# A change to a kernel

A Trainium2 kernel in Tile. Each change is traced through the code before it is run; then its result is given, and at the end why.

## The inputs

From the reference program:

~~~python
D_MODEL = 1024
BATCH = 1
SEQ = 256
DEPTH = 1
MEM_LEN = 256
D_MIX = D_MODEL
D_RWKV = D_MIX // 2
D_CONV = D_MIX - D_RWKV
RWKV_HEAD = 64
RWKV_HEADS = D_RWKV // RWKV_HEAD
CONV_WIDTH = 31
DECAY_LORA = 64
AAA_LORA = 64
MV_LORA = 32
GATE_LORA = 128
XA_HEADS = 4
XA_HEAD_DIM = D_MODEL // XA_HEADS
D_FF = -(-8 * D_MODEL // (3 * 256)) * 256
RMS_EPS = 1e-6
LN_EPS = 1e-5
GN_EPS = 64e-5
DECAY_SCALE = math.exp(-0.5)
N_RWKV_COLS = 3 * D_RWKV + DECAY_LORA + AAA_LORA + GATE_LORA
N_IN_FIRST = 2 * D_CONV + N_RWKV_COLS
N_IN_REST = N_IN_FIRST + MV_LORA
DEPTH_2 = 2
N_MIXERS = 2
N_A_LAYERS = (DEPTH_2 + N_MIXERS - 1) // N_MIXERS
N_B_LAYERS = DEPTH_2 // N_MIXERS
ATTN_HEAD_DIM = 128
ATTN_HEADS = D_MODEL // ATTN_HEAD_DIM
MOBA_BLOCK = 256
MOBA_TOPK = 3
Q_CHUNK = 128
ROPE_THETA = 10000.0
SSM_EXPAND = 2
SSM_D_INNER = SSM_EXPAND * D_MODEL
SSM_HEAD_DIM = 64
SSM_HEADS = SSM_D_INNER // SSM_HEAD_DIM
SSM_GROUPS = 8
SSM_HEADS_PER_GROUP = SSM_HEADS // SSM_GROUPS
def setup_inputs(seed=0):
    out = dict(first_inputs(seed))
    for name, value in second_inputs(seed + 1).items():
        if name != "x":
            out[name + "_2"] = value
    return out
def setup_inputs(seed=0):
    import zlib
    import numpy as np
    out = dict(_drawn_inputs(seed))
    spreads = {}
    factors = {'conv_ln_b': 3.551,
     'k_k': 7.281,
     'lnx_b': 4.956,
     'ffn1_norm_2': 3.38,
     'ffn2_norm_2': 3.835,
     'attn_q_norm_2': 8.0,
     'attn_k_norm_2': 8.0,
     'ssm_conv_b_2': 4.496,
     'ssm_norm_2': 8.103}
    for name, (base, spread) in spreads.items():
        noise = np.random.default_rng([zlib.crc32(name.encode()), seed]).standard_normal(out[name].shape)
        drawn = base * np.exp(spread * noise) if base else spread * noise
        out[name] = __import__('jax').numpy.asarray(drawn.astype(out[name].dtype))
    for name, factor in factors.items():
        out[name] = (out[name] * factor).astype(out[name].dtype)
    return out
~~~

## The kernel

This version passes the check below. Parts that the changes do not touch are left out, as marked.

~~~python
import math
from contextlib import ExitStack
import numpy as np
import concourse.bass as bass
import concourse.tile as tile
from concourse import mybir
F32 = mybir.dt.float32
F32R = mybir.dt.float32r
I32 = mybir.dt.int32
AF = mybir.ActivationFunctionType
ALU = mybir.AluOpType
AX = mybir.AxisListType
PSUM = bass.MemoryType.PSUM
ADD, SUB, MUL, MAX, MIN, POW = ALU.add, ALU.subtract, ALU.mult, ALU.max, ALU.min, ALU.pow
# ... lines 15 to 49 left out
    same = (p // 64) == (f // 64)
# ... lines 51 to 70 left out
def bmid(ap, n):
    return ap.unsqueeze(1).broadcast_to([ap.shape[0], n, ap.shape[1]])
def blast(ap, n):
    s = list(ap.shape)
    return ap.unsqueeze(len(s)).broadcast_to(s + [n])
# ... lines 76 to 79 left out
def _build(ctx, nc, tc, a):
    def mkpool(n, b, **k):
        return ctx.enter_context(tc.tile_pool(name=n, bufs=b, **k))
    cp = mkpool("cp", 1)
    praw = mkpool("praw", 2)
    pw = mkpool("pw", 4)
    p8 = mkpool("p8", 7)
    pr8 = mkpool("pr8", 1)
# ... lines 88 to 91 left out
    psb = mkpool("psb", 4, space=PSUM)
    mixing = ExitStack()
    psa = mixing.enter_context(tc.tile_pool(name="psu", bufs=3, space=PSUM))
    psf = mixing.enter_context(tc.tile_pool(name="psf", bufs=1, space=PSUM))
    V, S, G, PE = nc.vector, nc.scalar, nc.gpsimd, nc.tensor
# ... lines 97 to 106 left out
    def small(n):
        return pt.tile([128, n], F32, name="sm", tag="sm")
    def bank(pool=psb):
        return pool.tile([128, 2, 256], F32, name="bk", tag="bk" if pool is psb else "acc")
# ... lines 111 to 119 left out
    raw0 = praw.tile([128, 2048], F32, name="raw")
# ... lines 121 to 139 left out
    def rw(n, w):
        return row[:, ROW[n] - 512:ROW[n] - 512 + w]
# ... lines 142 to 145 left out
    def unit(src, wide=False, ahead=False, eng=None):
        nunit[0] += 1
        if wide and nunit[0] % 3 == 0:
            r = pr8.tile([128, 2048], F32, name="raw8")
        else:
            r = praw.tile([128, 2048], F32, name="raw")
        nc.sync.dma_start(r, src)
        if ahead:
            h = p8.tile([128, 2048], F32R, name="wh8", tag="s8")
            l = p8.tile([128, 2048], F32R, name="wl8", tag="s8")
            for i in range(2):
                c = slice(i * 1024, i * 1024 + 1024)
                S.copy(h[:, c], r[:, c])
                V.tensor_tensor(l[:, c], r[:, c], f(h[:, c]), SUB)
            return [h[:, 0:1024], h[:, 1024:2048]], [l[:, 0:1024], l[:, 1024:2048]]
        hs, ls = [], []
        for i in range(2):
            c = slice(i * 1024, i * 1024 + 1024)
            h = pw.tile([128, 1024], F32R, name="wh")
            S.copy(h, r[:, c])
            l = pw.tile([128, 1024], F32R, name="wl")
            (eng or V).tensor_tensor(l, r[:, c], f(h), SUB)
            hs.append(h)
            ls.append(l)
        return hs, ls
    class Unit(list):
        def __init__(self, src, ahead=False, eng=None):
            super().__init__(([], []))
            self.src, self.ahead, self.eng, self.n, self.dead = src, ahead, eng or V, 0, set()
        def load(self):
            nunit[0] += 1
            p, n = (pr8, "raw8") if nunit[0] % 3 == 0 else (praw, "raw")
            self.raw = p.tile([128, 2048], F32, name=n)
            nc.sync.dma_start(self.raw, self.src)
        def cast(self):
            c = slice(self.n * 1024, self.n * 1024 + 1024)
            if self.ahead:
                if self.n == 0:
                    self.t = p8.tile([128, 2048], F32R, name="wh8", tag="s8"), p8.tile([128, 2048], F32R, name="wl8", tag="s8")
                h, l = (t[:, c] for t in self.t)
            else:
                h, l = pw.tile([128, 1024], F32R, name="wh"), pw.tile([128, 1024], F32R, name="wl")
            S.copy(h, self.raw[:, c])
            self.eng.tensor_tensor(l, self.raw[:, c], f(h), SUB)
            self[0].append(h)
# ... lines 191 to 206 stand in the diff
            if Plan.ahead:
                return False
            Plan.ahead = 1
        elif not u.ahead:
            if Plan.live == 4:
                return False
            Plan.live += 1
        load_more()
        u.cast()
        if u.n == 2:
            Plan.at += 1
            load_more()
        return True
    def need(u, i):
        while isinstance(u, Unit) and u.n <= i:
            assert feed()
    def done(u, i):
        if isinstance(u, Unit) and i not in u.dead:
            u.dead.add(i)
            if not u.ahead:
                Plan.live -= 1
# ... lines 228 to 236 stand in the diff
        mm(bk[:, m], h[:, sl], xh[:, k], k == 0 and m == 0, False)
        mm(bk[:, m], h[:, sl], xl[:, k], False, False)
        mm(bk[:, m], l[:, sl], xh[:, k], False, k == last)
    def lin_pair(bks, us, xh, xl, k, last=7):
        for u in us:
            need(u, k // 4)
            if k % 4 == 3:
                done(u, k // 4)
        for lo_ in (False, True):
            for bk, (h, l) in zip(bks, us):
                h, l = h[k // 4], l[k // 4]
                for m in range(2):
                    sl = slice(k % 4 * 256 + m * 128, k % 4 * 256 + m * 128 + 128)
                    if lo_:
                        mm(bk[:, m], h[:, sl], xl[:, k], False, k == last)
                    else:
                        mm(bk[:, m], h[:, sl], xh[:, k], k == 0 and m == 0, False)
                        mm(bk[:, m], l[:, sl], xh[:, k], False, False)
    def linF(u, xh, xl, pool=None):
        bk = bank(pool or psb)
        for k in range(8):
            for m in range(2):
# ... lines 259 to 267 stand in the diff
            t = slice(m * 128, m * 128 + 128)
            mm(bk[:, m], xh[:, k, t], h[:, sl], k == 0 and m == 0, False)
            mm(bk[:, m], xl[:, k, t], h[:, sl], False, False)
            mm(bk[:, m], xh[:, k, t], l[:, sl], False, k == 7)
    def new_acc():
        return [bank(psa) for _ in range(4)]
    def flat(bk):
        return bk.rearrange("p a b -> p (a b)")
    def wide_step(bks, us, xh, xl, k, halves=(0, 1)):
        u, i = us[k // 4], k % 4 // 2
        need(u, i)
        if k % 2 and halves[-1]:
            done(u, i)
# ... lines 281 to 283 left out
        for th in halves:
# ... lines 285 to 288 left out
            mm(o, xl[:, k, t], h, False, k == 7)
    def down_part(acc, u, hh, hl, th, o, k, first, last):
        t, c = slice(th * 128, th * 128 + 128), slice(o * 512, o * 512 + 512)
        need(u, k)
        if th and o:
            done(u, k)
        h, l = u[0][k][:, c], u[1][k][:, c]
        bk = flat(acc[2 * th + o])
        mm(bk, hh[:, k, t], h, first and k == 0, False)
        mm(bk, hh[:, k, t], l, False, False)
        mm(bk, hl[:, k, t], h, False, last and k == 1)
# ... lines 300 to 317 stand in the diff
                    down_part(acc, v, hh, hl, th, o, k, False, True)
                fin.done(th, o)
                if th and o == 0 and fin.post is not None:
# ... lines 321 to 328 stand in the diff
        for k in range(2):
            for th in range(2):
                for o in range(2):
                    down_part(acc, u, hh, hl, th, o, k, first, False)
                    n += 1
                    if n % every == 0:
                        yield
    def run(g):
        for _ in g:
            pass
    def split(src, tag="f", hi=None, lo=None):
        hh = s2(tag, F32R) if hi is None else hi
        S.copy(hh, src)
        hl = s2(tag, F32R) if lo is None else lo
        V.tensor_tensor(hl, src, f(hh), SUB)
        return hh, hl
    def colsum(sqs, pool=psb):
        bk = bank(pool)
# ... lines 347 to 357 left out
        bk = bank(pool)
# ... lines 359 to 363 left out
    def sumsq(srcs, tag="n"):
        acc = None
        for j, src in enumerate(srcs):
# ... lines 367 to 372 left out
            acc = sq
    class Pre:
        def __init__(self, gname, gi=0):
            self.sq, self.g = [], (gname, gi)
        def step(self, j, src):
# ... lines 378 to 380 left out
            for m in range(2):
                k = 2 * j + m
                S.mul(self.xh[:, k], src[:, m], pc(gname, gi + k))
                V.scalar_tensor_tensor(self.xl[:, k], src[:, m], pc(gname, gi + k), f(self.xh[:, k]), MUL, SUB)
            sq = s2("n")
            S.activation(sq, src, AF.Square)
            if len(self.sq) == 1 and j < 3:
                G.tensor_tensor(sq, self.sq.pop(), sq, ADD)
            self.sq.append(sq)
        def r(self, pool=psb):
            return rstd(colsum(self.sq, pool), 1.0 / 1024, 1e-6)
    class PreT:
        def __init__(self, gname, gi=0):
            self.g, self.xh, self.ss = (gname, gi), None, small(4)
        def square(self, th, o, src):
            sq = s2("n")
            S.activation(flat(sq), src, AF.Square, accum_out=self.ss[:, 2 * th + o:2 * th + o + 1])
        def turn(self, xt, th, q):
            if self.xh is None:
                self.xh, self.xl = s8(F32R), s8(F32R)
            bk = flat(bank())
            for i in range(4):
                k = 4 * q + i
                PE.transpose(bk[:, i * 128:i * 128 + 128], xt[:, th, k * 128:k * 128 + 128], ident)
# ... lines 405 to 415 stand in the diff
            V.tensor_tensor(v, p[:, :, 0], p[:, :, 1], ADD)
            return rstd(v, 1.0 / 1024, 1e-6)
    class Fin:
        def __init__(self, xt, acc, nxt, post=None):
            self.xt, self.acc, self.nxt = xt, acc, nxt
            self.late = []
            if post is not None:
                self.gb = [flat(pcv.tile([128, 2, 256], F32, name="cv")) for _ in range(2)]
                for o in range(2):
                    nc.sync.dma_start(self.gb[o], a[post][o * 512:o * 512 + 512].partition_broadcast(128))
            self.post = post
# ... lines 427 to 432 stand in the diff
            if th:
                self.late.append(lambda: self.turn(1, o))
        def update(self, th, o):
            xt, c = self.xt, slice(o * 512, o * 512 + 512)
            x, y = xt[:, th, c], flat(self.acc[2 * th + o])
            if self.post is None:
                V.tensor_tensor(x, x, y, ADD)
                if self.nxt is None:
                    nc.sync.dma_start(a["out"][:, th, c], x)
                return
            if o == 0:
                self.ss = small(2)
            sq = s2("n")
            S.activation(flat(sq), y, AF.Square, accum_out=self.ss[:, o:o + 1])
            if o == 0:
                return
# ... lines 449 to 454 stand in the diff
                t = flat(s2())
                V.scalar_tensor_tensor(t, y, r, self.gb[o], MUL, MUL)
                V.tensor_tensor(x, x, t, ADD)
    def quads(xt):
        return [xt[:, 2 * j:2 * j + 2] for j in range(4)]
    def advance(gens):
        for g in list(gens):
            if next(g, "end") == "end":
                gens.remove(g)
    def lockstep(gens, fill=(), later=(), pace=1):
        gens, fill = list(gens), list(fill)
        while gens or fill:
            advance(gens)
            advance(fill)
            for _ in range(pace):
                advance(later)
    def seq(*gens):
        for g in gens:
            yield from g
    def weave(fill, chains):
# ... lines 475 to 486 stand in the diff
                    left.append((s, i, g))
                    continue
                w = next(g, "end")
                if w != "end":
# ... lines 491 to 498 stand in the diff
        for k in range(8):
            if transposed:
                linT_step(out[0], u, xh, xl, k)
            else:
                for m in range(2):
                    lin_step(out[0], u, xh, xl, k, m)
            if k % every == every - 1:
                yield
    def wide(us, out, late=(), halves=False):
        us, late = us(), list(late)
        out.extend((bank(psa), bank(psa)))
        if halves:
            for th in range(2):
                for k in range(8):
                    wide_step(out, us, xh, xl, k, (th,))
                    if k % 2:
                        if late:
                            late.pop(0)()
                        yield
            return
        for k in range(8):
            wide_step(out, us, xh, xl, k)
            yield
    load_consts("id", idt)
    nc.sync.dma_start(pk[:, 16:NPK], a["pk"][:, 16:NPK])
    pre = Pre("g0")
    pre.xh, pre.xl = xh, xl = s8(F32R), s8(F32R)
# ... lines 526 to 544 left out
    pre.sq = [pre.sq[3], pre.sq[1]]
# ... lines 546 to 548 left out
    wz = s2("c").rearrange("p a b -> p (a b)")
# ... lines 550 to 558 left out
    def mix(bk, mu0, tag="f", eng=G):
# ... lines 560 to 585 left out
    y_r = [None, None]
# ... lines 587 to 589 left out
        bk = bank(psa)
# ... lines 591 to 605 left out
        bk = bank(psf)
# ... lines 607 to 619 left out
        bk = bank(psf)
# ... lines 621 to 623 left out
        S.activation(sq, sq, AF.Exp, scale=-0.5)
# ... lines 625 to 639 left out
        bk = bank(psf)
# ... lines 641 to 652 left out
        V.tensor_tensor(bl.rearrange(p3, i=2), bb[:, :, 0:128], ps.rearrange(p3, i=2), MUL)
        G.tensor_tensor(kl.rearrange(p3, i=2), kp[:, :, 0:128], ps.rearrange(p3, i=2), MUL)
# ... lines 655 to 694 left out
    def chain(i):
# ... lines 696 to 710 left out
        bx = q4(bank())
# ... lines 712 to 717 left out
        for lv in range(6):
# ... lines 719 to 726 left out
            bx = q4(bank())
# ... lines 728 to 733 left out
            bx = h4(bank())
# ... lines 735 to 739 left out
            bx = h4(bank())
# ... lines 741 to 745 left out
        bx = q4(bank())
# ... lines 747 to 767 left out
        by = q4(bank())
# ... lines 769 to 795 left out
    hs = pr8.tile([128, 2048], F32, name="raw8")
    hp = hs[:, 0:1144].rearrange("p (i t) -> p i t", i=4)
    y_c = []
    def conv_units():
        G.memset(hp[:, :, 0:30], 0.0)
        held = []
# ... lines 802 to 826 left out
        bk = bank(psf)
# ... lines 828 to 874 left out
    def mem_v_unit(j, u, pool, late):
        mh_, ml_, rbm, rm = kv["x"]
        bk = bank(pool)
        for k in range(8):
            linT_step(bk, u, mh_, ml_, k)
            if k > 5:
                late.pop(0)()
        for h in range(2):
            S.mul(kv["v"][:, h, j * 256:j * 256 + 256], bk[:, h], rm[:, h:h + 1])
    acc = []
    def wout_units():
        acc.extend([bank(psa), bank(psa), bank(psa), bank(psf)])
        for j, y in enumerate([y_r[0], y_c[0]]):
            hl = split(y)
            yield from down_steps(acc, unit(a["wout"][2 - 2 * j]), lambda: hl, j == 0, 1)
    def consts():
        nc.sync.dma_start(wz, a["wz_"])
        load_consts("rw", p8.tile([128, 2048], F32, name="crw", tag="s8"))
# ... lines 893 to 896 left out
    PE_ONLY = {mybir.EngineType.PE}
    fill = [*mixes(0), *conv_units(), *mixes(1), mem_k(), mem_v(), wout_units()]
    with tc.manual_schedule(engines=PE_ONLY):
        weave(fill, [(9, consts()), (28, seq(front(0), back(0))), (24, mem_norm()), (59, chain(0)),
                     (59 + 7, chain(1)), (57, conv_taps()), (93, bonus(0)), (83, seq(front(1), bonus(1))),
                     (96, back(1)), (96 + 7, chain(2)), (96 + 7 + 8, chain(3))])
    km, vmf = kv["k"], kv["v"]
    xt = s8().rearrange("p a b -> p (a b)").rearrange("p (h d) -> p h d", h=2)
# ... lines 905 to 910 stand in the diff
        gu, dn = [g(0)], []
        for c in range(11):
            if c:
                dn.append(d(c - 1))
# ... lines 915 to 950 stand in the diff
        V.scalar_tensor_tensor(mx, mx, -1.0, scale_ap, MUL, MUL)
        P = s2("o")
        sm = small(2)
# ... lines 954 to 960 stand in the diff
        return P
    xh, xl = nxt.xh, nxt.xl
    oh = [None] * 4
    qb = [[] for _ in range(4)]
    r16 = small(2)
    def first_heads():
# ... lines 967 to 973 stand in the diff
    def mem_head(h):
        q = s2("c")
        S.copy(q, qb[h][0])
        yield 1
        bk = bank()
# ... lines 979 to 986 stand in the diff
                PE.transpose(bk[:, m, t * 128:t * 128 + 128], Pn[:, t, m * 128:m * 128 + 128], ident)
        Pt = s2("w")
        S.copy(Pt, bk)
        yield 3
        bk = bank()
        for d in range(2):
            for m in range(2):
                c = h * 256 + d * 128
# ... lines 995 to 1002 stand in the diff
        posf = small(2)
        V.tensor_copy(posf, pos)
# ... lines 1005 to 1009 left out
        def reduce_angle(x, period):
# ... lines 1011 to 1019 left out
            V.tensor_scalar(n, x, float(np.float32(1.0 / period)), MAGIC, MUL, ADD)
            n2 = s1()[:, 0:128]
            V.tensor_scalar(n2, n, MAGIC, None, SUB)
            for c in parts:
                y = s1()[:, 0:128]
# ... lines 1025 to 1035 stand in the diff
        S.activation(sn[:, 0:128], rr, AF.Sin)
        ab = s1()[:, 0:128]
        V.scalar_tensor_tensor(ab, rr, -1.0, rr, MUL, MAX)
# ... lines 1039 to 1047 stand in the diff
            for h in range(2):
                V.tensor_tensor(cg[:, h].rearrange("p (q t) -> p q t", q=2), bmid(sn[:, 128 + h * 64:192 + h * 64], 2), gv, MUL)
                V.tensor_tensor(sg_[:, h].rearrange("p (q t) -> p q t", q=2), bmid(sn[:, h * 64:h * 64 + 64], 2), gv, MUL)
            rope[n] = (cg, sg_)
# ... lines 1052 to 1059 stand in the diff
        late = dict(zip((1, 3) if before.post is None else (5, 7), before.late))
        xh, xl = pre.xh, pre.xl
        r = ru = None
        ts = {}
        last = []
        gu, dn = units
        def evict(c, b, th):
# ... lines 1067 to 1069 left out
            S.activation(t, b[:, 0], AF.Silu, scale=r[:, th:th + 1])
            V.scalar_tensor_tensor(t, b[:, 1], ru[:, th:th + 1], t, MUL, MUL)
        def turned(c):
# ... lines 1073 to 1076 left out
            return split(bk, "f")
        def turned_last(th):
            if not last:
                last.extend((s2("f", F32R), s2("f", F32R)))
# ... lines 1081 to 1085 left out
        for c in range(11):
            us = gu[c]
            b = bank(), bank()
            if c in (0, 10):
                for th in range(2):
# ... lines 1091 to 1099 left out
                    if c == 0 and th == 0:
                        r = pre.r()
                        ru = r
                        if post is None:
                            ru = small(2)
                            V.tensor_scalar(ru, r, 0.5, None, MUL)
                    if c and th:
                        feed()
                        feed()
                    evict(c, b[th], th)
            else:
                for k in range(8):
                    feed()
                    wide_step(b, us, xh, xl, k)
# ... lines 1114 to 1117 left out
            if 0 < c < 10:
                for _ in down_steps(acc, dn[c - 1], lambda: hl, c == 1):
                    feed()
        fin = Fin(xt, acc, nxt, post)
        def last_but_one(th):
# ... lines 1123 to 1135 stand in the diff
    xh, xl = nx.xh, nx.xl
    late_ = list(fin.late)
    def norms():
        r = nx.r()
        r2 = small(2)
        V.tensor_tensor(r2, r, r, MUL)
        norm.extend((r, r2))
# ... lines 1143 to 1148 left out
    def rope_norm(bks, n):
        with tc.high_priority():
            r, r2 = norm
            ss = small(8)
            s4 = ss.rearrange("p (h q) -> p h q", h=2)
            for h, bk in enumerate(bks):
# ... lines 1155 to 1177 left out
        bk = bank()
# ... lines 1179 to 1186 left out
    def pair(j):
# ... lines 1188 to 1190 left out
        yield from rope_norm(qk[j], both)
        qn, kn = both
        yield E0
# ... lines 1194 to 1196 left out
        yield E1
        sms = []
        for e in range(2):
# ... lines 1200 to 1203 left out
            V.tensor_tensor(sm[:, 0:384], bf[:, 0:384], C("cmask"), ADD)
            mx = small(2)
            V.tensor_reduce(mx[:, 0:1], sm[:, 0:128], AX.X, MAX)
            V.tensor_reduce(mx[:, 1:2], sm[:, 128:384], AX.X, MAX)
            V.tensor_scalar(mx, mx, -SC, None, MUL)
# ... lines 1209 to 1220 stand in the diff
                PE.transpose(bf[:, t * 128:t * 128 + 128], sms[e][:, t * 128:t * 128 + 128], ident)
            S.copy(sms[e][:, 0:384], bf[:, 0:384])
            PTs[2 * j + e] = sms[e]
            yield 1
    vb = [[] for _ in range(2)]
    vT = s8().rearrange("p (h c) t -> p h (c t)", h=2)
    def weigh(j):
        if j % 2 == 0:
            for h in range(2):
                S.mul(vT[:, h, j * 256:j * 256 + 512], flat(vb[j // 2][h]), norm[0][:, h:h + 1])
        yield 7 + j % 2 if j // 2 else 3 + j % 2
        bk = bank()
        for e in range(2):
            PT = PTs[2 * j + e]
            c = j * 256 + e * 128
            mm(bk[:, e], vT[:, 0, c:c + 128], PT[:, 0:256], e == 0, False)
# ... lines 1237 to 1257 stand in the diff
    V.tensor_scalar(na, na, -1.0, None, MUL)
    ohr = cp.tile([128, 32], F32R, name="ohr")
    V.tensor_copy(ohr, C("oneh"))
    for t in fin.late:
        t()
    xh, xl = nx.xh, nx.xl
    sv = {}
    bc = [[] for _ in range(8)]
    def first_units():
# ... lines 1267 to 1273 stand in the diff
    def steps():
        r = sv["r"]
# ... lines 1276 to 1283 left out
        sv["rb"] = rb
        yield 2
        bk = bank()
        for k in range(8):
            o = bk[0:32, 0]
            mm(o, dh[:, k], xh[:, k], k == 0, False)
            mm(o, dh[:, k], xl[:, k], False, False)
            mm(o, dl[:, k], xh[:, k], False, k == 7)
        dtF = s1()
        S.copy(dtF[0:32], bk[0:32, 0])
        yield 2
# ... lines 1295 to 1331 stand in the diff
        mm(bk[:, 0, 64:96], C("suf"), adt[:, 0:32], False, True)
        acT = sv["acT"] = cp.tile([128, 64], F32, name="acT")
        S.copy(acT, bk[:, 0, 0:64])
        dec0 = sv["dec0"] = cp.tile([128, 32], F32, name="dec0")
        S.activation(dec0, bk[:, 0, 64:96], AF.Exp)
        eac1 = sv["eac1"] = cp.tile([128, 32], F32, name="eac1")
        S.activation(eac1, bk[:, 0, 32:64], AF.Exp)
        bk = bank()
        for c in range(2):
            mm(bk[0:32, 0, c * 128:c * 128 + 128], adt[:, c * 32:c * 32 + 32], C("cum"), c == 0, True)
        ahl = sv["ahl"] = cp.tile([128, 256], F32R, name="ahl")
# ... lines 1343 to 1346 left out
        dth = cp.tile([128, 64], F32, name="dth")
        V.tensor_scalar(dth, dt, 0.5, None, MUL)
        dhf = sv["dhf"] = cp.tile([128, 32], F32, name="dhf")
        V.tensor_scalar(dhf, rw("d", 32), 0.5, None, MUL)
        rh = sv["rh"] = cp.tile([128, 2], F32, name="rh")
        V.tensor_scalar(rh, r, 0.5, None, MUL)
        rq = sv["rq"] = cp.tile([128, 2], F32, name="rq")
        V.tensor_tensor(rq, rh, rh, MUL)
        V.tensor_scalar(rq, rq, 1.0 / 256, None, MUL)
        sv["dtv"] = dth.rearrange("p (c h) -> p c h", c=2)
    def conv_unit(bk, t0):
        pb = s2raw()[:, 0:518].rearrange("p (m t) -> p m t", m=2)
        G.memset(pb[:, :, 0:3], 0.0)
        V.tensor_tensor(pb[:, :, 3:259], bk, bmid(sv["rb"], 2), MUL)
# ... lines 1361 to 1386 stand in the diff
            for e in range(2):
                hd = 4 * g + 2 * pr + e
                mm(ba[:, e], ohr[:, hd:hd + 1].broadcast_to([128, 128]), ahl, e == 0, True)
            M = s2()
            for e in range(2):
                hd = 4 * g + 2 * pr + e
                for c in range(2):
                    cs = slice(c * 128, c * 128 + 128)
                    S.activation(M[:, e, cs], ba[:, e, cs], AF.Relu, bias=acT[:, c * 32 + hd:c * 32 + hd + 1], scale=-1.0)
# ... lines 1396 to 1403 stand in the diff
        CB = s2("o")
# ... lines 1405 to 1418 stand in the diff
                PE.transpose(bk[:, c, i * 128:i * 128 + 128], xs[:, i, c * 128:c * 128 + 128], ident)
        b4 = bk.rearrange("p c (h d) -> p c h d", h=4)
        xd = s2()
# ... lines 1422 to 1436 stand in the diff
                hd = 2 * pr + e
                for c in range(2):
                    lw = Ms[pr][:, e, c * 128:c * 128 + 128]
# ... lines 1440 to 1442 left out
                    else:
                        byf = by[c].rearrange("p h d -> p (h d)")
# ... lines 1445 to 1451 stand in the diff
        V.tensor_tensor(y4[:, 1], y4[:, 1], xe, ADD)
        V.tensor_tensor(y, y, zs, MUL)
# ... lines 1454 to 1468 stand in the diff
                PE.transpose(bk[:, i, c * 128:c * 128 + 128], y[:, c, i * 128:i * 128 + 128], ident)
        if g < 4:
            hh, hl = (t[:, 2 * g:2 * g + 2] for t in ybig)
        else:
            hh, hl = s2("f", F32R), s2("f", F32R)
        for i in range(2):
# ... lines 1475 to 1494 stand in the diff
    def ta(w):
        n = w.shape[1] // 256
# ... lines 1497 to 1570 left out
~~~

## The check

Each version is built for the chip and then run in the instruction-level simulator with its race detector on. The run must end, and the outputs must be finite and agree with the reference within bounds. A version can fail by a data race, a semaphore race, a deadlock, NaN or inf, wrong values, a read of memory that it has not written, or a refusal by the build. The simulator fills memory that was never written with NaN and refuses most reads of bytes that still belong to an earlier tile. Tile gives a tile its slot at its first write; tiles of one tag take their slots in the order in which the code first writes them, while other ready work may be reordered; a deadlock over slots is found when the kernel is built. The race detector takes semaphore waits and drains, with what follows from them, as order. Queue order serves between TensorE's matmuls and transposes, except in the row-tile case below; on another engine it does not order a compute instruction's write after an earlier compute instruction's read, whatever the distance. It also counts as data races, when nothing orders them, two engines on one PSUM bank and 32-partition quadrant, reads included; two matmuls from different row tiles of one tiling mode into one bank and quadrant; and two Pool instructions in which different Q7 cores both read or both write the same 16 partitions, the cores being counted from each operand's start partition. A wait on an engine's compute instruction covers its earlier compute instructions. Most reads of SBUF or PSUM bytes last written under another tensor's name are refused, padding included.

## Change 1, to the kernel above

~~~diff
--- before.py
+++ after.py
@@ -191,16 +191,24 @@
             self[1].append(l)
             self.n += 1
     class Plan:
-        units, at, loaded, live, ahead = [], 0, 0, 0, 0
+        units, at, loaded, live, ahead, on = [], 0, 0, 0, 0, False
     def U(*args, **kw):
         Plan.units.append(Unit(*args, **kw))
         return Plan.units[-1]
+    def started(us):
+        out = []
+        for u in us:
+            out.append(Unit(None))
+            out[-1][:] = u
+            out[-1].n = 2
+        Plan.live, Plan.ahead = 2 * len(us), 0
+        return out
     def load_more():
         while Plan.loaded < min(len(Plan.units), Plan.at + 3):
             Plan.units[Plan.loaded].load()
             Plan.loaded += 1
     def feed():
-        if Plan.at == len(Plan.units):
+        if not Plan.on or Plan.at == len(Plan.units):
             return False
         u = Plan.units[Plan.at]
         if u.ahead and u.n == 0:
@@ -228,9 +236,6 @@
             elif len(u.dead) == 2:
                 Plan.ahead = 0
     def lin_step(bk, u, xh, xl, k, m, last=7):
-        need(u, k // 4)
-        if m and k % 4 == 3:
-            done(u, k // 4)
         h, l = u
         h, l = h[k // 4], l[k // 4]
         sl = slice(k % 4 * 256 + m * 128, k % 4 * 256 + m * 128 + 128)
@@ -259,9 +264,6 @@
                 lin_step(bk, u, xh, xl, k, m)
         return bk
     def linT_step(bk, u, xh, xl, k):
-        need(u, k // 4)
-        if k % 4 == 3:
-            done(u, k // 4)
         h, l = u[0][k // 4], u[1][k // 4]
         sl = slice(k % 4 * 256, k % 4 * 256 + 256)
         for m in range(2):
@@ -300,18 +302,16 @@
     def down_two(acc, u, yu, v, yv, fin):
         for th in range(2):
             hh, hl = yu(th)
-            if th:
-                feed()
             for o in range(2):
+                if not th:
+                    feed()
                 for k in range(2):
                     down_part(acc, u, hh, hl, th, o, k, False, False)
-                if not th:
-                    feed()
-            yield False
             if th and fin.post is None:
                 fin.turn(0, 0)
                 fin.turn(0, 1)
                 feed()
+                fin.squares(0)
             hh, hl = yv(th)
             for o in range(2):
                 for k in range(2):
@@ -321,8 +321,10 @@
                     fin.turn(0, 0)
                     fin.turn(0, 1)
                     feed()
-                yield False
-        feed()
+                    fin.squares(0)
+        if fin.post is None:
+            feed()
+        fin.squares(1)
     def down_steps(acc, u, yf, first, every=2):
         hh, hl = yf()
         n = 0
@@ -405,11 +407,11 @@
             t = slice(th * 128, th * 128 + 128)
             gname, gi = self.g
             with tc.high_priority():
-                for i in range(4):
-                    k, b = 4 * q + i, bk[:, i * 128:i * 128 + 128]
+                ks = [(4 * q + i, bk[:, i * 128:i * 128 + 128]) for i in range(4)]
+                for k, b in ks:
                     S.mul(self.xh[:, k, t], b, pc(gname, gi + k))
+                for k, b in ks:
                     V.scalar_tensor_tensor(self.xl[:, k, t], b, pc(gname, gi + k), f(self.xh[:, k, t]), MUL, SUB)
-            self.square(th, q, xt[:, th, q * 512:q * 512 + 512])
         def r(self):
             v = small(2)
             p = self.ss.rearrange("p (h o) -> p h o", o=2)
@@ -427,6 +429,10 @@
         def turn(self, th, q):
             if self.nxt is not None:
                 self.nxt.turn(self.xt, th, q)
+        def squares(self, th):
+            if self.nxt is not None:
+                for o in range(2):
+                    self.nxt.square(th, o, self.xt[:, th, o * 512:o * 512 + 512])
         def done(self, th, o):
             with tc.high_priority():
                 self.update(th, o)
@@ -449,6 +455,7 @@
             v = small(1)
             V.tensor_tensor(v, self.ss[:, 0:1], self.ss[:, 1:2], ADD)
             r = rstd(v, 1.0 / 1024, 1e-6, n=1)
+            feed()
             for o in range(2):
                 c = slice(o * 512, o * 512 + 512)
                 x, y = xt[:, th, c], flat(self.acc[2 * th + o])
@@ -475,12 +482,10 @@
         due, n = [(s, i, g) for i, (s, g) in enumerate(chains)], 0
         fill = list(fill)
         while due or fill:
-            w = next(fill[0], "end") if fill else False
-            if w == "end":
+            if fill and next(fill[0], "end") == "end":
                 fill.pop(0)
                 if fill:
                     continue
-                w = False
             left = []
             for s, i, g in due:
                 if s > n:
@@ -491,8 +496,6 @@
                     left.append((n + (w or 1), i, g))
             due = left
             n += 1
-            if w is not False:
-                feed()
     def pieces(u, out, transposed=False, every=2):
         u = u()
         out.append(bank(psa))
@@ -905,6 +908,21 @@
     S.dma_start(xt, a["x"])
     order = tc.manual_schedule(engines=PE_ONLY)
     order.__enter__()
+    yc = split(y_c[1])
+    yl = split(y_r[1])
+    u, v = unit(a["wout"][1]), unit(a["wout"][3])
+    um = unit(a["wkv"][7])
+    uq = unit(a["wq"][0]), unit(a["wq"][1])
+    nxt = PreT("g2")
+    fin = Fin(xt, acc, nxt, "g1r")
+    down_two(acc, u, lambda th: yc, v, lambda th: yl, fin)
+    mem_v_unit(3, um, psb, fin.late)
+    mixing.close()
+    psa = mkpool("psa", 4, space=PSUM)
+    def outs_of(n, l, get, acc):
+        acc.extend(new_acc())
+        for g in range(l - 2):
+            yield from down_steps(acc, unit(a[n][g], True), lambda: get[g], g == 0)
     def plan_ffn(wgu, wd, l):
         g = lambda c: (U(a[wgu][l * 22 + 2 * c], ahead=True), U(a[wgu][l * 22 + 2 * c + 1]))
         d = lambda c: U(a[wd][l * 11 + c])
@@ -915,36 +933,23 @@
             if c < 10:
                 gu.append(g(c + 1))
         return gu, dn + [d(10)]
-    uq = [U(a["wq"][i]) for i in range(4)]
-    uo = [U(a["wo"][i]) for i in range(4)]
     uf = [plan_ffn("wgu", "wdn", 0), plan_ffn("f1gu", "f1d", 0)]
-    uqk = [(U(a["wqk"][2 * j], ahead=True), U(a["wqk"][2 * j + 1])) for j in range(4)]
-    uv = [(U(a["wv"][2 * j]), U(a["wv"][2 * j + 1])) for j in range(2)]
-    uao = [U(a["wao"][i]) for i in range(4)]
+    uqk = U(a["wqk"][0], ahead=True), U(a["wqk"][1])
     uf += [plan_ffn("f2gu", "f2d", 0), plan_ffn("f1gu", "f1d", 1)]
-    ubc = [U(a["wxbc"][8 + i], ahead=i == 0, eng=(V, G)[i > 1 and i % 2]) for i in range(8)]
-    uxz = [(U(a["wxbc"][g]), U(a["wz"][g], eng=G)) for g in range(8)]
-    uso = [U(a["wso"][i]) for i in range(8)]
+    ubc = U(a["wxbc"][8], ahead=True), U(a["wxbc"][9])
     uf.append(plan_ffn("f2gu", "f2d", 1))
-    yc = split(y_c[1])
-    yl = split(y_r[1])
-    u, v = unit(a["wout"][1]), unit(a["wout"][3])
-    um = unit(a["wkv"][7])
-    nxt = PreT("g2")
-    fin = Fin(xt, acc, nxt, "g1r")
-    run(down_two(acc, u, lambda th: yc, v, lambda th: yl, fin))
-    mem_v_unit(3, um, psb, fin.late)
-    mixing.close()
-    psa = mkpool("psa", 4, space=PSUM)
-    rest = tc.manual_schedule(engines={mybir.EngineType.Activation, mybir.EngineType.DVE, mybir.EngineType.Pool})
-    rest.__enter__()
-    def outs_of(us, get, fins, nxt, post, acc):
-        acc.extend(new_acc())
-        l = len(us)
-        for g in range(l - 2):
-            yield from down_steps(acc, us[g], lambda: get[g], g == 0)
-        fins.append(Fin(xt, acc, nxt, post))
-        yield from down_two(acc, us[l - 2], lambda th: get[l - 2], us[l - 1], lambda th: get[l - 1], fins[0])
+    IN_ORDER = {mybir.EngineType.Activation, mybir.EngineType.DVE}
+    def stretch(n, l, get, acc, nxt, post, layers):
+        u, v = unit(a[n][l - 2], True), unit(a[n][l - 1], True)
+        with tc.manual_schedule(engines=IN_ORDER):
+            u, v = started((u, v))
+            Plan.on = True
+            fin = Fin(xt, acc, nxt, post)
+            down_two(acc, u, lambda th: get[l - 2], v, lambda th: get[l - 1], fin)
+            for units, nx, po in layers:
+                fin = ffn(units, fin.nxt, fin, nx and PreT(*nx), po)
+            Plan.on = False
+        return fin
     def softmax_T(bk, scale_ap):
         mx = small(2)
         V.tensor_reduce(mx, bk, AX.X, MAX)
@@ -954,7 +959,6 @@
         for h in range(2):
             S.activation(P[:, h], bk[:, h], AF.Exp, bias=mx[:, h:h + 1], scale=scale_ap[:, h:h + 1],
                          accum_out=sm[:, h:h + 1])
-        yield 1
         V.reciprocal(sm, sm)
         for h in range(2):
             V.tensor_scalar(P[:, h], P[:, h], sm[:, h:h + 1], None, MUL)
@@ -967,7 +971,7 @@
         qb[0].append(bank())
         qb[1].append(bank())
         for k in range(8):
-            lin_pair((qb[0][0], qb[1][0]), uq[:2], xh, xl, k)
+            lin_pair((qb[0][0], qb[1][0]), uq, xh, xl, k)
             if k == 7:
                 V.tensor_scalar(r16, nxt.r(), 1.0 / 16, None, MUL)
             yield
@@ -979,8 +983,8 @@
         for t in range(2):
             for k in range(2):
                 mm(bk[:, t], q[:, k, t * 128:t * 128 + 128], km[:, 2 * h + k], t == 0 and k == 0, k == 1)
-        Pn = yield from softmax_T(bk, r16)
-        yield 1
+        Pn = softmax_T(bk, r16)
+        yield 2
         bk = bank()
         for t in range(2):
             for m in range(2):
@@ -995,8 +999,6 @@
                 mm(bk[:, d], vmf[:, m, c:c + 128], Pt[:, m], d == 0 and m == 0, m == 1)
         oh[h] = split(bk)
     acc = []
-    nxt2 = PreT("g4")
-    fins = []
     rope = {}
     def rope_tables():
         load_consts("at", s2("y").rearrange("p a b -> p (a b)"))
@@ -1025,11 +1027,8 @@
                 V.scalar_tensor_tensor(y, n2, -c, x, MUL, ADD)
                 x = y
             return x
-        yield
         ang = reduce_angle(ang, 2 * math.pi * 4096.0)
-        yield
         ang = reduce_angle(ang, 2 * math.pi)
-        yield
         rr = s1()[:, 0:128]
         V.tensor_scalar(rr, ang, math.pi, -math.pi, MIN, MAX)
         sn = s1("k")
@@ -1039,9 +1038,7 @@
         ab2 = s1()[:, 0:128]
         V.tensor_scalar(ab2, ab, -1.0, math.pi / 2, MUL, ADD)
         S.activation(sn[:, 128:256], ab2, AF.Sin)
-        yield
         for n in ("qn", "kn"):
-            yield
             cg = s1("v").rearrange("p (h t) -> p h t", h=2)
             sg_ = s1("v").rearrange("p (h t) -> p h t", h=2)
             gv = rw(n, 128).rearrange("p (q t) -> p q t", q=2)
@@ -1052,8 +1049,8 @@
         yield
     fill = [first_heads()]
     for h in (2, 3):
-        fill.append(pieces(lambda h=h: uq[h], qb[h]))
-    fill.append(outs_of(uo, oh, fins, nxt2, "g3r", acc))
+        fill.append(pieces(lambda h=h: unit(a["wq"][h], True), qb[h]))
+    fill.append(outs_of("wo", 4, oh, acc))
     weave(fill, [(8, mem_head(0)), (9, mem_head(1)), (11, mem_head(2)), (15, mem_head(3)), (16, rope_tables())])
     def ffn(units, pre, before, nxt, post=None):
         acc = new_acc()
@@ -1123,13 +1120,10 @@
             if th:
                 turned_last(1)
             return hl
-        run(down_two(acc, dn[9], last_but_one, dn[10], lambda th: last, fin))
+        down_two(acc, dn[9], last_but_one, dn[10], lambda th: last, fin)
         return fin
-    pre, fin = nxt2, fins[0]
-    nx = PreT("f1", 0)
-    fin = ffn(uf[0], pre, fin, nx, "g5r")
-    pre, nx = nx, PreT("mx", 0)
-    fin = ffn(uf[1], pre, fin, nx)
+    fin = stretch("wo", 4, oh, acc, PreT("g4"), "g3r", [(uf[0], ("f1", 0), "g5r"), (uf[1], ("mx", 0), None)])
+    nx = fin.nxt
     xh, xl = nx.xh, nx.xl
     qk = [[] for _ in range(4)]
     norm = []
@@ -1209,12 +1203,11 @@
             su = small(2)
             S.activation(sm[:, 0:128], sm[:, 0:128], AF.Exp, bias=mx[:, 0:1], scale=SC, accum_out=su[:, 0:1])
             S.activation(sm[:, 128:384], sm[:, 128:384], AF.Exp, bias=mx[:, 1:2], scale=SC, accum_out=su[:, 1:2])
-            yield 1
             V.reciprocal(su, su)
             S.mul(sm[:, 0:128], sm[:, 0:128], su[:, 0:1])
             S.mul(sm[:, 128:384], sm[:, 128:384], su[:, 1:2])
             sms.append(sm)
-        yield E2
+            yield E2 if e else 1
         for e in range(2):
             bf = bank().rearrange("p a b -> p (a b)")
             for t in range(3):
@@ -1237,21 +1230,17 @@
             mm(bk[:, e, 128:256], vT[:, 1, c:c + 128], PT[:, 256:384], False, True)
         ao[j] = split(bk, "o")
     ao = [None] * 4
-    acc, fins = [], []
-    nx2 = PreT("f2", 0)
-    fill = [wide(lambda: uqk[0], qk[0], late_, True)]
+    acc = []
+    fill = [wide(lambda: uqk, qk[0], late_, True)]
     for j in range(1, 4):
-        fill.append(wide(lambda j=j: uqk[j], qk[j]))
+        fill.append(wide(lambda j=j: (unit(a["wqk"][2 * j], True, ahead=True), unit(a["wqk"][2 * j + 1], True)), qk[j]))
     for j in range(2):
-        fill.append(wide(lambda j=j: uv[j], vb[j]))
-    fill.append(outs_of(uao, ao, fins, nx2, None, acc))
-    E0, E1, E2 = 7, 2, 4
+        fill.append(wide(lambda j=j: (unit(a["wv"][2 * j], True), unit(a["wv"][2 * j + 1], True)), vb[j]))
+    fill.append(outs_of("wao", 4, ao, acc))
+    E0, E1, E2 = 7, 3, 7
     weave(fill, [(8 * j + 8, pair(j)) for j in range(4)] + [(39 + 8 * (j // 2), weigh(j)) for j in range(4)])
-    pre, fin = nx2, fins[0]
-    nx = PreT("f1", 8)
-    fin = ffn(uf[2], pre, fin, nx)
-    pre, nx = nx, PreT("mx", 8)
-    fin = ffn(uf[3], pre, fin, nx)
+    fin = stretch("wao", 4, ao, acc, PreT("f2", 0), None, [(uf[2], ("f1", 8), None), (uf[3], ("mx", 8), None)])
+    nx = fin.nxt
     load_consts("ss", s2("y").rearrange("p a b -> p (a b)"))
     na = cp.tile([128, 32], F32, name="na")
     S.activation(na, rw("alog", 32), AF.Exp)
@@ -1267,7 +1256,7 @@
         bc[0].append(bank(psa))
         bc[1].append(bank(psa))
         for k in range(8):
-            lin_pair([b[0] for b in bc[0:2]], ubc[:2], xh, xl, k)
+            lin_pair([b[0] for b in bc[0:2]], ubc, xh, xl, k)
             if k == 7:
                 sv["r"] = nx.r()
             yield
@@ -1295,37 +1284,36 @@
         bk = bank()
         for m in range(2):
             PE.transpose(bk[:, 0, m * 32:m * 32 + 32], dtF[0:32, m * 128:m * 128 + 128], ident[0:32, 0:32])
-        with tc.high_priority():
-            pre = small(64)
-            for m in range(2):
-                V.scalar_tensor_tensor(pre[:, m * 32:m * 32 + 32], bk[:, 0, m * 32:m * 32 + 32], r[:, m:m + 1], rw("dtb", 32), MUL, ADD)
-            ab = small(64)
-            V.scalar_tensor_tensor(ab, pre, -1.0, pre, MUL, MIN)
-            ue = small(64)
-            S.activation(ue, ab, AF.Exp)
-            de = small(64)
-            V.tensor_scalar(de, ue, 2.0, None, ADD)
-            rd = small(64)
-            V.reciprocal(rd, de)
-            ss = small(64)
-            V.tensor_tensor(ss, ue, rd, MUL)
-            s2q = small(64)
-            V.tensor_tensor(s2q, ss, ss, MUL)
+        pre = small(64)
+        for m in range(2):
+            V.scalar_tensor_tensor(pre[:, m * 32:m * 32 + 32], bk[:, 0, m * 32:m * 32 + 32], r[:, m:m + 1], rw("dtb", 32), MUL, ADD)
+        ab = small(64)
+        V.scalar_tensor_tensor(ab, pre, -1.0, pre, MUL, MIN)
+        ue = small(64)
+        S.activation(ue, ab, AF.Exp)
+        de = small(64)
+        V.tensor_scalar(de, ue, 2.0, None, ADD)
+        rd = small(64)
+        V.reciprocal(rd, de)
+        ss = small(64)
+        V.tensor_tensor(ss, ue, rd, MUL)
+        s2q = small(64)
+        V.tensor_tensor(s2q, ss, ss, MUL)
+        acc_p = small(64)
+        V.tensor_scalar(acc_p, s2q, 1.0 / 15, 1.0 / 13, MUL, ADD)
+        for cf in (11, 9, 7, 5, 3, 1):
+            t1 = small(64)
+            V.tensor_tensor(t1, acc_p, s2q, MUL)
             acc_p = small(64)
-            V.tensor_scalar(acc_p, s2q, 1.0 / 15, 1.0 / 13, MUL, ADD)
-            for cf in (11, 9, 7, 5, 3, 1):
-                t1 = small(64)
-                V.tensor_tensor(t1, acc_p, s2q, MUL)
-                acc_p = small(64)
-                V.tensor_scalar(acc_p, t1, 1.0 / cf, None, ADD)
-            t1 = small(64)
-            V.tensor_tensor(t1, acc_p, ss, MUL)
-            t2 = small(64)
-            V.tensor_scalar(t2, pre, 0.0, None, MAX)
-            dt = sv["dt"] = cp.tile([128, 64], F32, name="dt")
-            V.scalar_tensor_tensor(dt, t1, 2.0, t2, MUL, ADD)
-            adt = cp.tile([128, 64], F32, name="adt")
-            V.tensor_tensor(adt.rearrange("p (c h) -> p c h", c=2), dt.rearrange("p (c h) -> p c h", c=2), bmid(na, 2), MUL)
+            V.tensor_scalar(acc_p, t1, 1.0 / cf, None, ADD)
+        t1 = small(64)
+        V.tensor_tensor(t1, acc_p, ss, MUL)
+        t2 = small(64)
+        V.tensor_scalar(t2, pre, 0.0, None, MAX)
+        dt = sv["dt"] = cp.tile([128, 64], F32, name="dt")
+        V.scalar_tensor_tensor(dt, t1, 2.0, t2, MUL, ADD)
+        adt = cp.tile([128, 64], F32, name="adt")
+        V.tensor_tensor(adt.rearrange("p (c h) -> p c h", c=2), dt.rearrange("p (c h) -> p c h", c=2), bmid(na, 2), MUL)
         yield 14
         bk = bank()
         mm(bk[:, 0, 0:64], C("cum"), adt, True, True)
@@ -1361,26 +1349,25 @@
         cur = s2()
         for m in range(2):
             S.activation(cur[:, m], pb[:, m, 0:256], AF.Identity, bias=pc("sb", t0 + m), scale=pc("sw", (t0 + m) * 4))
-        yield 1
-        for j in range(1, 4):
-            for m in range(2):
+            for j in range(1, 4):
                 tap(cur[:, m], pb[:, m, j:j + 256], pc("sw", (t0 + m) * 4 + j))
         return cur
     Bt, Ct = s8(), s8()
     def states(i):
         t = Ct if i // 4 else Bt
         j = i % 4
-        cur = yield from conv_unit(bc[i][0], 16 + 2 * i)
+        S.activation(t[:, 2 * j:2 * j + 2], conv_unit(bc[i][0], 16 + 2 * i), AF.Silu)
         yield 1
-        S.activation(t[:, 2 * j:2 * j + 2], cur, AF.Silu)
     yo = [None] * 8
     ybig = [s8(F32R), s8(F32R)]
     def group(g):
         dec0, eac1, acT, ahl, dhf, rh, rq, dtv = (sv[n] for n in ("dec0", "eac1", "acT", "ahl", "dhf", "rh", "rq", "dtv"))
         hs = slice(4 * g, 4 * g + 4)
-        xs = yield from conv_unit(bx[g][0], 2 * g)
+        xs = conv_unit(bx[g][0], 2 * g)
         th = s2("n")
         S.activation(th, xs, AF.Tanh, scale=0.5)
+        V.scalar_tensor_tensor(xs, th, 1.0, xs, ADD, MUL)
+        yield 1
         Ms = []
         for pr in range(2):
             ba = bank()
@@ -1396,8 +1383,6 @@
             S.activation(M, M, AF.Exp, scale=-1.0)
             Ms.append(M)
             yield 1
-            if pr == 0:
-                V.scalar_tensor_tensor(xs, th, 1.0, xs, ADD, MUL)
         bf = bank().rearrange("p a b -> p (a b)")
         mm(bf[:, 0:256], Bt[:, g, 0:128], Ct[:, g], True, True)
         mm(bf[:, 256:384], Bt[:, g, 128:256], Ct[:, g, 128:256], False, True)
@@ -1405,14 +1390,14 @@
         V.tensor_tensor(CB[:, 0, 0:128], bf[:, 0:128], C("cum"), MUL)
         V.tensor_tensor(CB[:, 0, 128:256], bf[:, 256:384], C("cum"), MUL)
         S.copy(CB[:, 1, 0:128], bf[:, 128:256])
-        yield 1
+        for M in Ms:
+            V.tensor_tensor(M, M, bmid(CB[:, 0], 2), MUL)
+        yield D0
         bz = bzs[g][0]
         zs = s2("c")
         for c in range(2):
             S.activation(zs[:, c], bz[:, c], AF.Tanh, scale=rh[:, c:c + 1])
-        for M in Ms:
-            V.tensor_tensor(M, M, bmid(CB[:, 0], 2), MUL)
-        yield 1
+        V.scalar_tensor_tensor(zs, zs, 1.0, bz, ADD, MUL)
         bk = bank()
         for c in range(2):
             for i in range(2):
@@ -1422,15 +1407,13 @@
         xd4 = xd.rearrange("p c (h d) -> p c h d", h=4)
         y = s2("f")
         y4 = y.rearrange("p c (h d) -> p c h d", h=4)
-        V.scalar_tensor_tensor(zs, zs, 1.0, bz, ADD, MUL)
         for c in range(2):
             V.tensor_tensor(xd4[:, c], b4[:, c], blast(dtv[:, c, hs], 64), MUL)
+            V.tensor_tensor(y4[:, c], b4[:, c], blast(dhf[:, hs], 64), MUL)
         xe = s1("v").rearrange("p (h d) -> p h d", h=4)
         G.tensor_tensor(xe, xd4[:, 0], blast(dec0[:, hs], 64), MUL)
-        for c in range(2):
-            V.tensor_tensor(y4[:, c], b4[:, c], blast(dhf[:, hs], 64), MUL)
         xdf = xd.rearrange("p c d -> p (c d)")
-        yield 2
+        yield D1
         by = [q4(bank()), q4(bank())]
         for pr in range(2):
             for e in range(2):
@@ -1445,7 +1428,6 @@
                         mm(byf[:, hd * 128 - 64:hd * 128 + 64], lw, xdf[:, o - 64:o + 64], False, True)
         bo = bank()
         mm(bo[:, 0], CB[:, 1, 0:128], xe.rearrange("p h d -> p (h d)"), True, True)
-        yield 1
         for c in range(2):
             V.tensor_tensor(y4[:, c], by[c][:, :, 0:64], y4[:, c], ADD)
         V.tensor_tensor(xe, bo[:, 0].rearrange("p (h d) -> p h d", h=4), blast(eac1[:, hs], 64), MUL)
@@ -1454,15 +1436,13 @@
         rs = small(2)
         for c in range(2):
             S.activation(zs[:, c], y[:, c], AF.Square, accum_out=rs[:, c:c + 1])
-        yield 1
         V.tensor_tensor(rs, rs, rq, MUL)
         V.tensor_scalar(rs, rs, 1e-6, None, ADD)
         G.tensor_tensor(rs, rs, mh[:, 0:2], POW)
         G.tensor_tensor(rs, rs, rh, MUL)
-        yield 2
         for c in range(2):
             S.mul(y[:, c], y[:, c], rs[:, c:c + 1])
-        yield 1
+        yield D2
         bk = bank()
         for i in range(2):
             for c in range(2):
@@ -1475,20 +1455,19 @@
             S.mul(hh[:, i], bk[:, i], pc("sn", 2 * g + i))
             V.scalar_tensor_tensor(hl[:, i], bk[:, i], pc("sn", 2 * g + i), f(hh[:, i]), MUL, SUB)
         yo[g] = (hh, hl)
+    D0, D1, D2 = 2, 6, 11
     bx, bzs = [[] for _ in range(8)], [[] for _ in range(8)]
     fill = [first_units()]
     for i in range(2, 8):
-        fill.append(pieces(lambda i=i: ubc[i], bc[i]))
+        fill.append(pieces(lambda i=i: unit(a["wxbc"][8 + i], True, eng=(V, G)[i % 2]), bc[i]))
     for g in range(8):
-        fill.append(pieces(lambda g=g: uxz[g][0], bx[g]))
-        fill.append(pieces(lambda g=g: uxz[g][1], bzs[g], True))
-    acc_, fins = [], []
-    nx2 = PreT("f2", 8)
-    fill.append(outs_of(uso, yo, fins, nx2, None, acc_))
+        fill.append(pieces(lambda g=g: unit(a["wxbc"][g], True), bx[g]))
+        fill.append(pieces(lambda g=g: unit(a["wz"][g], True, eng=G), bzs[g], True))
+    acc_ = []
+    fill.append(outs_of("wso", 8, yo, acc_))
     weave(fill, [(8, steps()), (11, states(0)), (11, states(1))] + [(3 + 4 * i, states(i)) for i in range(2, 8)] +
           [(35 + 8 * g, group(g)) for g in range(8)])
-    ffn(uf[4], nx2, fins[0], None)
-    rest.__exit__(None, None, None)
+    stretch("wso", 8, yo, acc_, PreT("f2", 8), None, [(uf[4], None, None)])
     order.__exit__(None, None, None)
 def lay_out(inp):
     g = {k: np.asarray(v) for k, v in inp.items()}
~~~

### Trace

1. Diff, in order.
 - `Plan.on`, `started`, and a `feed` that returns False while `on` is False.
 - `need`/`done` removed from `lin_step` and `linT_step`.
 - `down_two` stops being a generator; its feeds move; squares move from `PreT.turn` to `Fin.squares`.
 - `Fin.update` gains a feed.
 - `weave` stops feeding.
 - Wout tail moved; `uq` becomes two plain `unit` calls; `outs_of` loads its own units.
 - The plan keeps only `uf`, `uqk` and `ubc[0:2]`.
 - `stretch` wraps down_two and ffn in an in-order Activation/DVE section; `rest` removed.
 - `softmax_T` and `conv_unit` become plain functions; yields retimed in `pair`, `states` and `group`.
 - Weave fills use `unit(..., True)`. Tags touched: raw (praw, 2 slots), raw8 (pr8, 1 slot), wh/wl (4 each), s8 (7).

2. Do the functions that lost their yields still get called as functions? `down_two` loses both `yield False` lines and is called plainly in the wout tail, `stretch` and `ffn`. `softmax_T` loses its only `yield 1`, and the call is `Pn = softmax_T(bk, r16)`. `conv_unit` likewise. In `weave`, `w` is now set only by `w = next(g, "end")`, directly before its use. All consistent.

3. `started`: `Unit(None)` is filled by `out[-1][:] = u`, two lists of two tiles, with `n = 2`, so `need` never feeds. `Plan.live = 4` matches four plain wh/wl halves, and `done` in `down_part` at `th and o` lowers it. `load` is never called on these, so `src=None` is harmless.

4. Squares: `PreT.square` reads `xt[:, th, c]` after `fin.update` wrote it for both `o`. `squares(0)` runs at th=1, after both th=0 updates; `squares(1)` comes last. The four columns of `ss` are all written before `r()` reads them. With `nxt` None the guard returns. Nothing is read unwritten.

5. First weave timing. `first_heads` takes n=0..7, the pieces for heads 2 and 3 take 8..11 and 12..15, and `outs_of` starts at 16. `mem_head(0)` runs at 8, 9, 11, 14 and sets `oh[0]` at 14. `mem_head(1)` ends at 15 and is needed at 20. Heads 2 and 3 end at 17 and 21, before `stretch`. No `None` is unpacked.

6. State-space weave: bc ends at n=31, and group g's bz ends at 39+8g. `group(g)` steps at 35+8g, +1, +1, +1, +2 and reads bz at 40+8g. `yo[g]` is set 22 steps after its start, at 57+8g; `yo[5]` at 97 is needed at 116. Closed. In the attention weave `ao[0]` is set at 42 and needed at 48. The yields inside `rope_norm` are left out, so `pair` cannot be timed exactly.

7. Does any planned unit get used while `feed` is off? `uqk` is consumed by `wide_step`, whose `need` does `assert feed()`, after `Plan.on = False`. Both units must therefore reach n=2 inside the first stretch. Plan order ends d8, g10a, g10b, d9, d10, uqk0, uqk1. In ffn at c=10, th=1 kills g10, and `feed(); feed()` can cast d10, giving live=4 (d9, d10) and ahead=0. Some lines there are left out. The final `down_two` with post None feeds four times. The two at th=0 cast uqk0, which needs no live slot. The one after u's th=1 parts, when d9 is dead and live=2, casts uqk1 half 0. The final one casts half 1. The count just suffices, so the assertion is not shown to fire.

8. What does that last feed leave behind? `feed` ends with `if u.n == 2: Plan.at += 1` then `load_more()`, and `load_more` loads while `Plan.loaded < min(len(Plan.units), Plan.at + 3)`. With `at` now on uf[2]'s g0a, units g0a, g0b and g1a are all loaded. `Plan.on` is not tested there, and `len(Plan.units)` includes all later units. Three consecutive values of `nunit` give one raw8 and two raw. Pools: praw 2 slots, pr8 1 slot. All three raw slots now hold uf[2] data.

9. Who frees them? Only `cast` of those units, reached by `feed`, which stays off until the second `stretch`. Before that, in program order, the attention weave calls `unit(a["wqk"][2], True, ahead=True)`. `nunit` continues, so its tile falls in the class that g0a holds: raw8 if g0a is raw8; if not, a raw slot held by one of the preloads. Its `nc.sync.dma_start(r, src)` must wait for a uf[2] cast.

10. Could that cast be scheduled early and break the wait? g0a is `ahead=True`, so its cast first writes a `wh8` of tag s8. The weave's wqk[2] unit also writes `wh8`/`wl8` of tag s8, and earlier in code. Tiles of one tag are first written in code order, so g0a's `wh8` waits for wqk[2]'s `wh8`, written by `S.copy(h[:, c], r[:, c])`, which reads the raw tile that has no slot. g0b's cast writes `wh`, behind the weave's own `wh` tiles from wqk[3] and later, which also need raw slots. g1a is s8 again. The loop closes: raw slot, g0a cast, s8 order, wqk[2] copy, raw slot. Seven s8 slots do not help, because the order binds, not the count.

11. In the version before, every unit after the wout tail came from the plan, so raws were consumed in the order they were loaded; mixing `unit` with a plan that reads ahead breaks that. The same pattern recurs before the state-space weave with uf[4]'s units and `unit(a["wxbc"][10], True, ...)`. The first weave is safe: nothing is planned-loaded before `Plan.on` first turns True.

12. Remaining: PSUM `acc` banks are still four from psa, filled by `outs_of` and finished by `down_two`. Dropping high_priority in `steps` changes order only; Tile supplies the waits.

13. Weighing: the slot cycle of steps 8 to 10 holds on every schedule and is found at build. If the feed count in step 7 fell short, the assert would stop the trace instead, but the printed lines make the count complete. The forecast is a deadlock over the raw slots.

Verdict before the run: it deadlocks (chance of passing: 14 in 100).

### Result

The version deadlocked.

~~~text
DeadlockException: Deadlock detected!
Tile raw8_6444 (needed by I-6445, InstDMACopy from kernel.py::152) is waiting for a slot of tag 'raw8' (without tag= or offset=, a tile's tag is its name) of pool 'pr8' (bufs=1); all of that tag's slots are held by raw8_6251.
Tile raw_6452 (needed by I-6453, InstDMACopy from kernel.py::152) is waiting for a slot of tag 'raw' (without tag= or offset=, a tile's tag is its name) of pool 'praw' (bufs=2); all of that tag's slots are held by raw_6261, raw_6360.
If the tiles on a line above must be live at the same time, raise bufs= for their tag or give some of them another tag.
  line 1545, in kernel: with tile.TileContext(nc) as tc:
~~~

## Trying a fix

Steps 8 to 10 found it: raw8_6251, raw_6261 and raw_6360 are the preloads of step 8; raw8_6444 and raw_6452 are the weave's wqk[2] and wqk[3]. Each stretch must see only its own units; planning uf[4] late also closes step 11's repeat.

~~~diff
--- before.py
+++ after.py
@@ -936,7 +936,4 @@
     uf = [plan_ffn("wgu", "wdn", 0), plan_ffn("f1gu", "f1d", 0)]
     uqk = U(a["wqk"][0], ahead=True), U(a["wqk"][1])
-    uf += [plan_ffn("f2gu", "f2d", 0), plan_ffn("f1gu", "f1d", 1)]
-    ubc = U(a["wxbc"][8], ahead=True), U(a["wxbc"][9])
-    uf.append(plan_ffn("f2gu", "f2d", 1))
     IN_ORDER = {mybir.EngineType.Activation, mybir.EngineType.DVE}
     def stretch(n, l, get, acc, nxt, post, layers):
@@ -1240,4 +1237,6 @@
     E0, E1, E2 = 7, 3, 7
     weave(fill, [(8 * j + 8, pair(j)) for j in range(4)] + [(39 + 8 * (j // 2), weigh(j)) for j in range(4)])
+    uf += [plan_ffn("f2gu", "f2d", 0), plan_ffn("f1gu", "f1d", 1)]
+    ubc = U(a["wxbc"][8], ahead=True), U(a["wxbc"][9])
     fin = stretch("wao", 4, ao, acc, PreT("f2", 0), None, [(uf[2], ("f1", 8), None), (uf[3], ("mx", 8), None)])
     nx = fin.nxt
@@ -1468,4 +1467,5 @@
     weave(fill, [(8, steps()), (11, states(0)), (11, states(1))] + [(3 + 4 * i, states(i)) for i in range(2, 8)] +
           [(35 + 8 * g, group(g)) for g in range(8)])
+    uf.append(plan_ffn("f2gu", "f2d", 1))
     stretch("wso", 8, yo, acc_, PreT("f2", 8), None, [(uf[4], None, None)])
     order.__exit__(None, None, None)
~~~

With the plan ending at uqk, and later at ubc, load_more stops there, so each weave finds all three raw slots free once those units are cast. The order of casts does not change, and need finds uqk and ubc complete as before. The risk is a second slot cycle in the ordered Activation and DVE stretches, or in the retimed weaves, that the first deadlock hid. A pass is more likely than not. Chance of passing: 70 in 100.

The patched version passed the check.

The pass bears out that the reported deadlock came from loading past `uqk`, and the check found no second fault behind it; the patched version was not run on a chip. The patch cures the fault for the check. It gives up only the preloading of `uf[2]` and `uf[4]` units across the two weaves. The two boundaries were mended together, so the run does not prove the `uf[4]` line by itself.

## Why change 1 failed

The rule that decides the case comes from the check's statement: tiles of one tag are first written in the order of the code. A preloaded tile cannot give its slot to a load when a reader of the tile writes a tile of some tag, and an earlier tile of that tag is filled from that load. Before the change every unit after the wout tail came from the plan, so raw tiles were read in the order in which they were loaded.

On a chip. The build stops while the instructions are being ordered, so no program exists and nothing reaches a chip.

The trace in hindsight. Steps 8 to 10 decided it, and the message bears them out: the holders are one raw8 and two raw tiles, as step 8 counted.

Step 7 rested partly on left-out ffn lines. The weave reaches its later units only if both `uqk` units are fully cast, so the result settles that doubt: the feeds sufficed and no assertion fired first. Step 13 was still wrong to say that the printed lines make the count complete. Its placing of the `uqk0` casts is doubtful. The first preload's load precedes both halves and the second's follows them, yet only nine ids lie between `raw8_6251` and `raw_6261`. That is too few for a DMA, two tiles, four cast instructions and the six `mm` calls between the two feeds at th=0. The first half was probably cast before `down_two`, which does not change the outcome.

Step 9 left open which class the first preload held; waiter `raw8_6444` makes it raw8. The attention timing in step 6 stays partly unseen because `rope_norm` is left out.

Step 11's second occurrence, with `uf[4]` preloads before the state-space weave, was not run by itself. The patched version lacks it, since the plan ends at `ubc` until the last stretch.

To carry over. Where a change mixes direct loads with a plan that loads ahead from the same slots, check at the point where the plan pauses which tiles are loaded but not yet read. Then check whether anything, here the code order of a tag that the readers write, keeps a reader of those tiles behind the loads that need their slots.
